# A change to a kernel

A Trainium2 kernel in raw Bass. Each change is traced through the code before it is run; then its result is given, and at the end why.

## The inputs

From the reference program:

~~~python
D_MODEL = 1024
BATCH = 1
SEQ = 512
DEPTH = 2
DEC_BATCH = 8
DEC_SEQ = 8
PAST_LEN = 2048
PAGE_SIZE = 128
N_EVEN = (DEPTH + 1) // 2
N_ODD = DEPTH // 2
EPS = 1e-6
CHUNK = 128
A_W = D_MODEL // 2
A_G = 4
A_C = A_W // A_G
B_W = D_MODEL // 2
HB = 8
NB = B_W // HB
W_LORA = 64
A_LORA = 64
G_LORA = 128
P_B = 3 * B_W + W_LORA + A_LORA + G_LORA
GN_EPS = 64e-5
C_W = D_MODEL // 2
NBLK = 8
BW = C_W // NBLK
CONV_W = 4
LRU_C = 8.0
H_D = 8
HD = 64
N_KV = 2
H_I = 8
D_I = 32
TOPK_MAX = 256
Q_BLOCK = 128
P_D = H_D * HD + 2 * N_KV * HD + H_I * D_I + D_I + H_I
ROPE_THETA = 500000.0
P_EVEN = 2 * A_W + P_B
P_ODD = 2 * C_W + P_D
MEM = 256
XH = 4
XHD = D_MODEL // XH
D_FF = ((8 * D_MODEL // 3 + 255) // 256) * 256
kernel_name = 'hybrid_gmlp_rwkv7_rglru_dsa_decode_step'
~~~

The reference program's inputs, by name, type and shape:

~~~text
x_prompt: float32 [1, 512, 1024]
x_sample: float32 [8, 8, 1024]
mem_prompt: float32 [1, 256, 1024]
state_rwkv: float32 [1, 8, 8, 64, 64]
state_rwkv_shift: float32 [1, 8, 1792]
state_lru_h: float32 [1, 8, 512]
state_lru_conv: float32 [1, 8, 3, 512]
cache_attn_k: float32 [1, 160, 128, 2, 64]
cache_attn_v: float32 [1, 160, 128, 2, 64]
cache_attn_kidx: float32 [1, 160, 128, 32]
cache_mem_k: float32 [2, 8, 256, 4, 256]
cache_mem_v: float32 [2, 8, 256, 4, 256]
page_table: int32 [8, 16]
norm_mix: float32 [2, 1024]
norm_x: float32 [2, 1024]
norm_mem: float32 [2, 1024]
norm_ffn: float32 [2, 1024]
norm_final: float32 [1024]
w_xq: float32 [2, 1024, 1024]
w_xk: float32 [2, 1024, 1024]
w_xv: float32 [2, 1024, 1024]
w_xo: float32 [2, 1024, 1024]
w_ff_gate: float32 [2, 1024, 2816]
w_ff_up: float32 [2, 1024, 2816]
w_ff_down: float32 [2, 2816, 1024]
e_w_in: float32 [1, 1024, 2816]
e_w_out: float32 [1, 1024, 1024]
a_ln_g: float32 [1, 512]
a_ln_b: float32 [1, 512]
a_ws: float32 [1, 4, 128, 128]
a_bs: float32 [1, 4, 128]
b_mu: float32 [1, 1792]
b_w0: float32 [1, 512]
b_wB: float32 [1, 64, 512]
b_a0: float32 [1, 512]
b_aB: float32 [1, 64, 512]
b_gB: float32 [1, 128, 512]
b_kk: float32 [1, 512]
b_ka: float32 [1, 512]
b_rk: float32 [1, 8, 64]
b_gn_g: float32 [1, 512]
b_gn_b: float32 [1, 512]
o_w_in: float32 [1, 1024, 2088]
o_w_out: float32 [1, 1024, 1024]
c_conv_w: float32 [1, 4, 512]
c_conv_b: float32 [1, 512]
c_wx: float32 [1, 8, 64, 64]
c_bx: float32 [1, 512]
c_wa: float32 [1, 8, 64, 64]
c_ba: float32 [1, 512]
c_lambda: float32 [1, 512]
~~~

## The kernel

This version passes the check below. Parts that the changes do not touch are left out, as marked.

~~~python
from contextlib import ExitStack
import numpy as np
import concourse.bass as bass
from concourse import mybir
ALU = mybir.AluOpType
ACT = mybir.ActivationFunctionType
F32 = mybir.dt.float32
I32 = mybir.dt.int32
F32R = mybir.dt.float32r
AX_X = mybir.AxisListType.X
ds = bass.ds
P = 128
D = 1024
KT = D // P
TP, NS, LS = 512, 8, 8
TS = NS * LS
T = TP + TS
HT = T // 2
# ... lines 19 to 28 left out
NCH, CH = 4, 128
RC = 64
NRC = TP // RC
LEVELS = 6
SLOTS = 4
SLOT = 1408
DECAY = float(np.exp(-0.5))
TOPK_P, TOPK_S = 128, 256
LK = PAST + LS
BIG = 1e30
# ... lines 39 to 45 stand in the diff
_n = 0
for _name, _w in (("mix0", 8), ("mix1", 8), ("x0", 8), ("x1", 8), ("mem0", 8), ("mem1", 8), ("ffn0", 8), ("ffn1", 8),
                  ("final", 8), ("ln_g", 4), ("ln_b", 4), ("mu", 14), ("w0", 4), ("a0", 4), ("k_k", 4), ("k_a", 4),
                  ("r_k", 4), ("gn_g", 4), ("gn_b", 4), ("conv_w", 16), ("conv_b", 4), ("bx", 4), ("ba", 4),
                  ("lam", 4)):
    PCOL[_name] = (_n, _w)
    _n += _w
NPAR = _n
def shape_constants():
    c = {}
# ... lines 56 to 90 left out
    c["spread"] = f(e)
# ... lines 92 to 100 left out
    c["seq_cols"] = f(np.broadcast_to((np.arange(64)[None, :] // LS == np.arange(NS)[:, None]).reshape(1, -1),
                                      (P, NS * 64)))
    c["seq_rows"] = f((i[:, None] % 64) // LS == np.arange(NS)[None, :])
    return c
def rotary(head, theta=500000.0):
# ... lines 106 to 108 left out
    pos = np.concatenate([np.arange(TP), np.tile(PAST + np.arange(LS), NS)]).astype(np.float32)
# ... lines 110 to 123 left out
class Chain:
# ... lines 125 to 131 left out
    def enter(self, i, per):
        self.base, self.per, self.k = self.n, per, 0
        self.n = i * per + self.base
    def leave(self, count):
        assert self.k == self.per, (self.k, self.per)
        self.n = self.base + count * self.per
# ... lines 138 to 140 left out
    def __init__(self, src, n_out, kt, per_out=1):
        self.src, self.n_out, self.kt, self.per_out = src, n_out, kt, per_out
# ... lines 143 to 157 left out
def build(nc, a, out):
# ... lines 159 to 161 left out
    def S(name):
        if name not in sems:
            sems[name] = ctx.enter_context(nc.semaphore(name))
        return sems[name]
    with ctx:
# ... lines 167 to 169 left out
        H = sb("H", KT * T)[:, :].rearrange("p (k t) -> p k t", k=KT)
        PJt = sb("PJ", EW_T * T)
        PJ = PJt[:, :].rearrange("p (k t) -> p k t", k=EW_T)
# ... lines 173 to 186 left out
        ps = ctx.enter_context(nc.psum_tensor("ps", [P, 8, 512], F32))
        def C(name):
            o, w = CCOL[name]
            return cst[:, o:o + w]
# ... lines 191 to 193 left out
        def two(ap):
            return ap.rearrange("p (a b) -> p a b", a=2)
        def pair(b):
            return ps[:, b:b + 2, 0:HT]
# ... lines 198 to 215 left out
        def weights_in(sp, g):
            src = a[g.src]
            w = g.kt * P
            for at, k, reps in g.steps():
                def body(it):
                    for j in range(k):
# ... lines 222 to 224 left out
                        sp.dma_start(ring[:, b % SLOTS, 0:w], src[it * SLOTS + (at + j)]).then_inc(S(f"slot{b % SLOTS}"), 16)
# ... lines 226 to 255 left out
        def take(dve, g, dst, add):
            for at, k, reps in g.steps():
                def body(it):
                    for j in range(k):
# ... lines 260 to 266 left out
                        if add:
                            nc.vector.tensor_tensor(d, pair(bank), d, ALU.add).then_inc(S("out_taken"), 1)
                        else:
                            nc.vector.tensor_copy(d, pair(bank)).then_inc(S("out_taken"), 1)
# ... lines 271 to 305 left out
        def high(act, g, it, c):
# ... lines 307 to 310 left out
            nc.scalar.activation(WH[:, c % 2, :], ring[:, b % SLOTS, 0:D], ACT.Copy).then_inc(S("w_high"), 1)
# ... lines 312 to 315 left out
        def split_high(act, g, ready=None, step=None):
            for c in range(2):
                high(act, g, 0, c)
            for k in range(KT):
                if ready:
                    ready(k)
                nc.scalar.activation(HH[:, k, :], H[:, k, :], ACT.Copy).then_inc(S("h_high"), 1)
# ... lines 323 to 337 left out
        def split_take(dve, g, dst=None, add=False, step=None):
            def take_one(it, c):
# ... lines 340 to 342 left out
                if add:
                    nc.vector.tensor_tensor(d, pair(bank), d, ALU.add).then_inc(S("out_taken"), 1)
                else:
                    nc.vector.tensor_copy(d, pair(bank)).then_inc(S("out_taken"), 1)
# ... lines 347 to 356 left out
        def norm_act(act, n, x_ready):
# ... lines 358 to 361 left out
            nc.scalar.activation(two(RMS), pair(4), ACT.Sqrt, bias=eps[:, 0:1], scale=1.0 / D).then_inc(S("norm_root"), 1)
# ... lines 363 to 369 left out
        def norm_dve(dve, n, x_ready, gain, link, g=None):
# ... lines 371 to 396 left out
        def bc(ap, n):
            return ap.unsqueeze(1).broadcast_to([ap.shape[0], n, ap.shape[1]])
        def a_act(act):
# ... lines 400 to 403 left out
            nc.scalar.activation(two(A_MU), pair(6), ACT.Sqrt, bias=eps[:, 0:1], scale=1.0 / AW).then_inc(S("a_root"), 1)
        def column_sums(pe, src, bank, lhsT, n=4):
# ... lines 406 to 431 left out
        def a_dve(dve, link):
# ... lines 433 to 453 left out
            nc.vector.tensor_tensor(H[:, 0:4, 0:TP], A_U[:, :, 0:TP], ps[:, 0:4, :], ALU.mult).then_inc(S("a_out"), 1)
# ... lines 455 to 459 left out
        KI, LC = PJ[:, 0:4, :], PJ[:, 4:8, :]
# ... lines 461 to 474 left out
        TM = carve(2048).rearrange("p (x q n) -> p x q n", x=4, q=4)
        ALt = carve(2560)
        AL = ALt.rearrange("p (l q n) -> p l q n", l=5, q=4)
        MTb, Mb, Yb, Gb, W1, Ub, Sb, AKK = (f4(carve(512)) for _ in range(8))
        ARt = carve(512).rearrange("p (q x n) -> p q x n", q=4, x=2)
        RDc = f4(carve(256))
        PC = carve(4)
        S0 = carve(NS * 256).rearrange("p (b q n) -> p b q n", b=NS, q=4)
        assert at[0] <= 13584, at
        W1b, Ub2, Vb2, Sbb = (f4(ALt[:, n * 512:(n + 1) * 512]) for n in range(4))
        def seqs(ap):
            return ap.rearrange("p k (b t) -> p k b t", b=NS)
        def b_pre_dve(dve, link):
# ... lines 488 to 502 left out
            nc.vector.tensor_copy(SHO[:, :, 0:1], PB[:, :, TP - 1:TP]).then_inc(S("b_shift"), 1)
            nc.vector.tensor_copy(SHO[:, :, 1:9], seqs(PB[:, :, TP:T])[:, :, :, LS - 1]).then_inc(S("b_shift"), 1)
# ... lines 505 to 509 left out
            for k in range(4):
                nc.vector.tensor_tensor_scan(LC[:, k, :], RESET, KD[:, k, :], 0.0, ALU.mult, ALU.add).then_inc(S("b_scan"), 1)
            dve.wait_ge(S("b_sig"), 10)
            dve.wait_ge(S("b_products"), 3)
            nc.vector.tensor_copy(GT, all_banks).then_inc(S("b_gate"), 1)
# ... lines 515 to 526 left out
            nc.vector.tensor_tensor(KD, LC, KD, ALU.subtract).then_inc(S("b_before"), 1)
# ... lines 528 to 534 left out
        all_banks = ps[:, :, 0:HT]
        def b_pre_act(act):
# ... lines 537 to 542 left out
            for k in range(4):
                nc.scalar.activation(two(KD[:, k, :]), pair(2 * k), ACT.Sigmoid, bias=G("w0", k)).then_inc(S("b_sig"), 1)
            act.wait_ge(S("b_products"), 2)
            for k in range(4):
                nc.scalar.activation(two(BI[:, k, :]), pair(2 * k), ACT.Sigmoid, bias=G("a0", k)).then_inc(S("b_sig"), 1)
# ... lines 548 to 552 left out
            nc.scalar.activation(RD, LC, ACT.Exp, scale=-1.0).then_inc(S("b_decay"), 1)
            act.wait_ge(S("b_decay"), 2)
            nc.scalar.activation(LC, LC, ACT.Exp).then_inc(S("b_decay"), 1)
# ... lines 556 to 580 left out
        def banks(b):
            return f4(ps[:, b, :])
        def spread(dst, src, mask=None):
            d = dst.rearrange("p q (h t) -> p q h t", h=2)
            s = src.unsqueeze(2).broadcast_to([P, 4, 2, 64])
            m = heads3.unsqueeze(1).broadcast_to([P, 4, 2, 64]) if mask is None else mask
            return nc.vector.tensor_tensor(d, s, m, ALU.mult)
# ... lines 588 to 600 left out
        def chunk_pe(pe, n, levels, sample):
# ... lines 602 to 618 left out
            for l in range(1, levels):
# ... lines 620 to 627 left out
                for s, qs in enumerate(STREAMS):
# ... lines 629 to 631 left out
                    for j, q in enumerate(range(4)[qs]):
# ... lines 633 to 635 left out
            mm4(6, TM[:, 0], MTb)
            mm4(7, AKK, TM[:, 3]).then_inc(S("c_w1mm"), 1)
# ... lines 638 to 641 left out
            for q in range(4):
                nc.tensor.matmul(banks(4)[:, q, :], W1[:, q, :], Sb[:, q, :], start=True, stop=False)
                mm = nc.tensor.matmul(banks(4)[:, q, :], MTb[:, q, :], Gb[:, q, :], start=False, stop=True)
# ... lines 645 to 647 left out
            for q in range(4):
                o = ps[:, 5, q * 64:(q + 1) * 64]
                nc.tensor.matmul(o, Sb[:, q, :], RDc[:, q, :], start=True, stop=False)
                nc.tensor.matmul(o, Ub[:, q, :], ARt[:, q, 0, :], start=False, stop=False)
                mm = nc.tensor.matmul(o, TM[:, 3, q, :], ARt[:, q, 1, :], start=False, stop=True)
            for q in range(4):
                nc.tensor.matmul(banks(7)[:, q, :], TM[:, 1, q, :], Ub[:, q, :], start=True, stop=False)
                mm = nc.tensor.matmul(banks(7)[:, q, :], TM[:, 2, q, :], TM[:, 3, q, :], start=False, stop=True)
            mm.then_inc(S("c_smm"), 1)
        def chunk_act(act, n, levels, sample):
            act.wait_ge(S("c_turned"), n + 1)
            nc.scalar.activation(TM.rearrange("p x q n -> p x (q n)"), ps[:, 0:4, :], ACT.Copy).then_inc(S("c_tm"), 1)
            for l in range(1, levels):
                for s, qs in enumerate(STREAMS):
                    act.wait_ge(S("c_ymm"), 2 * (5 * n + l) + (s - 1))
                    nc.scalar.activation(Yb[:, qs], stream(3 * s, s), ACT.Copy).then_inc(S("c_y"), 1)
            act.wait_ge(S("c_w1mm"), n + 1)
            nc.scalar.activation(W1, banks(6), ACT.Copy).then_inc(S("c_w1"), 1)
# ... lines 666 to 668 left out
            nc.scalar.activation(KD[:, :, ds(n * 64, 64)], ps[:, 5, 0:256].rearrange("p (q t) -> p q t", q=4),
                                 ACT.Copy).then_inc(S("c_yout"), 1)
        def chunk_pool(pool, n, levels, sample):
            pool.wait_ge(S("c_at"), n + 1)
            for l in range(1, levels):
                nc.gpsimd.tensor_tensor(AL[:, l - 1], AT4, bc(C(f"level{l}"), 4), ALU.mult).then_inc(S("c_level"), 1)
        AT4 = Ub
        def spread_x(x, n, k):
            spread(XB[:, x], (KD, BI, KI, V)[x][:, :, ds(n * 64 + 64 * k, 64)]).then_inc(S("c_spread"), 1)
        def chunk_rest(n, k):
            nc.vector.tensor_copy(RDc, RD[:, :, ds(n * 64 + 64 * k, 64)]).then_inc(S("c_spread"), 1)
            nc.vector.tensor_copy(PC, LC[:, :, ds(n * 64 + (64 * k + 63), 1)].rearrange("p q o -> p (q o)"))\
              .then_inc(S("c_spread"), 1)
        def chunk_dve(dve, n, levels, sample, link):
            strict, incl = (C("strict_s"), C("incl_s")) if sample else (C("strict"), C("incl"))
            dve.wait_ge(S("c_products"), n + 1)
            nc.vector.tensor_tensor(AT4, banks(4), bc(strict, 4), ALU.mult).then_inc(S("c_at"), 1)
            dve.wait_ge(S("c_at"), n + 1)
            link(nc.vector.tensor_tensor(MTb, AT4, bc(C("level0"), 4), ALU.mult))
            nc.vector.tensor_tensor(MTb, bc(C("ident"), 4), MTb, ALU.subtract).then_inc(S("c_mt0"), 1)
            nc.vector.tensor_tensor(AKK, banks(5), bc(strict, 4), ALU.mult).then_inc(S("c_masked"), 1)
            for x in range(2):
                nc.vector.tensor_tensor(ARt[:, :, x, :], banks(6)[:, :, 64 * x:64 * x + 64], bc(incl, 4), ALU.mult)\
                  .then_inc(S("c_masked"), 1)
            dve.wait_ge(S("c_mturned"), n + 1)
            nc.vector.tensor_copy(Mb, banks(7)).then_inc(S("c_m0"), 1)
            for l in range(1, levels):
                if not sample and 2 <= l < 6:
                    spread_x(l - 2, n, 1)
                for s, qs in enumerate(STREAMS):
# ... lines 699 to 702 left out
            nc.vector.tensor_copy(Gb, banks(7)).then_inc(S("c_g"), 1)
            if sample:
                return
            dve.wait_ge(S("c_umm"), n + 1)
            nc.vector.tensor_scalar(Ub, banks(4), -1.0, None, ALU.mult).then_inc(S("c_u"), 1)
            dve.wait_ge(S("c_smm"), n + 1)
            link(nc.vector.tensor_tensor(Sb, Sb, banks(7), ALU.add))
            link(nc.vector.tensor_tensor(Sb, Sb, PC.unsqueeze(2).broadcast_to([P, 4, P]), ALU.mult))
            chunk_rest(n, 1)
        def sample_state_pe(pe):
            pe.wait_ge(S("c_g"), NRC + 1)
            pe.wait_ge(S("c_w1"), NRC + 1)
# ... lines 715 to 766 stand in the diff
            flat = lambda v: v.rearrange("p k (a b) -> p (k a) b", a=2)
            link(nc.vector.scalar_tensor_tensor(flat(KD), all_banks, -1.0 / 64, flat(KD), ALU.mult, ALU.add))
            nc.vector.tensor_tensor(RD, KD, KD, ALU.mult).then_inc(S("b_ysq"), 1)
            dve.wait_ge(S("b_root"), 2)
            link(nc.vector.reciprocal(LC, LC))
            link(nc.vector.tensor_tensor(KD, KD, LC, ALU.mult))
            for k in range(4):
                link(nc.vector.tensor_scalar(KD[:, k, :], KD[:, k, :], G("gn_g", k), G("gn_b", k), ALU.mult, ALU.add))
            for k in range(4):
                nc.vector.scalar_tensor_tensor(LC[:, k, :], R[:, k, :], G("r_k", k), K[:, k, :], ALU.mult, ALU.mult)\
                  .then_inc(S("b_bonus"), 1)
            dve.wait_ge(S("b_products"), 7)
            link(nc.vector.tensor_tensor(flat(RD), all_banks, flat(V), ALU.mult))
            link(nc.vector.tensor_tensor(RD, RD, KD, ALU.add))
            nc.vector.tensor_tensor(RD, RD, GT, ALU.mult).then_inc(S("b_out"), 1)
        def b_post_pe(pe):
            pe.wait_ge(S("c_yout"), NRC + CREDIT)
            pe.wait_ge(S("s_state"), NS)
# ... lines 785 to 789 left out
            head_sums(LC).then_inc(S("b_products"), 1)
        def b_post_act(act):
            act.wait_ge(S("b_products"), 6)
            nc.scalar.activation(LC.rearrange("p k (a b) -> p (k a) b", a=2), all_banks, ACT.Sqrt, bias=eps[:, 1:2],
# ... lines 794 to 830 left out
        def memory_product(pe, g, keys):
            for at, k, reps in g.steps():
# ... lines 833 to 849 left out
                with pe.Fori(0, reps) as it:
# ... lines 851 to 864 left out
        def cross_pool(pool, l):
# ... lines 866 to 870 left out
            with pool.Fori(0, XH) as h:
                n = h + 4 * l
                pool.wait_ge(S("x_logits"), n + CREDIT)
                nc.gpsimd.tensor_copy(XQS, XQ[:, ds(h * 2, 2), 0:TP]).then_inc(S("x_q"), 1)
                for i in range(2):
                    pool.wait_ge(S("y_logits"), h * 2 + max(8 * l + i - 1, 0) + CREDIT)
                    for hh in range(XH):
                        q = XQ[:, 2 * hh:2 * hh + 2, ds(h * (2 * LS) + (TP + i * LS), LS)]
                        nc.gpsimd.tensor_copy(YQZ[i][:, 2 * hh:2 * hh + 2, LS * hh:LS * hh + LS], q).then_inc(S("y_q"), 1)
                pool.wait_ge(S("x_outmm"), n + CREDIT)
                nc.gpsimd.tensor_copy(XVS, MV[:, :, ds(h * XHD, XHD)]).then_inc(S("x_v"), 1)
        def cross_pe(pe, l):
            def x_logits(h, k):
                n = h + (4 * l + k)
                pe.wait_ge(S("x_q"), n + 1)
                pe.wait_ge(S("x_p"), n * 4 + CREDIT)
# ... lines 887 to 892 left out
            def y_logits(h, i):
# ... lines 894 to 896 left out
                pe.wait_ge(S("y_p"), m + CREDIT)
# ... lines 898 to 901 left out
                mm.then_inc(S("y_logits"), 1)
            def turn(h, last):
# ... lines 904 to 920 left out
                mm.then_inc(S("x_outmm"), 1)
# ... lines 922 to 943 left out
        def cross_dve(dve, l, link):
# ... lines 945 to 949 left out
            def y_maxima(h, i):
                m = h * 2 + (8 * l + i)
                dve.wait_ge(S("y_logits"), m + 1 + CREDIT)
# ... lines 953 to 955 left out
            def turn(h, last):
                n = h + 4 * l
                dve.wait_ge(S("x_p"), n * 4 + 4 + CREDIT)
# ... lines 959 to 967 left out
                for i in range(2):
                    m = h * 2 + (8 * l + i)
                    dve.wait_ge(S("y_p"), m + 1 + CREDIT)
# ... lines 971 to 976 left out
                for i in range(2):
# ... lines 978 to 980 left out
                    nc.vector.tensor_copy(H[:, :, ds(h * (2 * LS) + (TP + i * LS), LS)], o).then_inc(S("y_out"), 1)
# ... lines 982 to 987 left out
        def cross_act(act, l):
            def x_exp(h, k):
# ... lines 990 to 992 left out
                for i in range(4):
                    nc.scalar.activation(XP[:, i, :], ps[:, i // 2, (i % 2) * MEM:(i % 2 + 1) * MEM], ACT.Exp,
                                         bias=XST[:, 4 + i:5 + i], scale=XSC, accum_out=XST[:, 8 + i:9 + i])\
                      .then_inc(S("x_p"), 1)
            def y_exp(h, i):
                m = h * 2 + (8 * l + i)
                act.wait_ge(S("y_bias"), m + 1)
                nc.scalar.activation(YP[i], ps[0:32, 6, 0:MEM], ACT.Exp, bias=YST[:, 4 * i + 1:4 * i + 2], scale=XSC,
                                     accum_out=YST[:, 4 * i + 2:4 * i + 3]).then_inc(S("y_p"), 1)
            def turn(h, last):
# ... lines 1003 to 1006 left out
                act.wait_ge(S("x_outmm"), h + (4 * l + 1) + CREDIT)
# ... lines 1008 to 1016 left out
        def gate_step(act, g, l):
            def step(it, c):
                if c % 2 == 0:
                    nc.scalar.activation(two(SGt[:, c // 2 % 2, :]), pair(2 * ((g.o0 + c) % 2)), ACT.Silu).then_inc(S("silu"), 1)
# ... lines 1021 to 1037 left out
        Q1, K1, V1, QI, KW = PJ[:, 8:12, :], PJ[:, 12, :], PJ[:, 13, :], PJ[:, 14:16, :], PJ[:, 16, :]
# ... lines 1039 to 1047 left out
        def c_dve(dve, link):
            taken(G_OIN)(dve)
            dve.wait_ge(S("lru_in"), 16 * 3)
            nc.vector.tensor_copy(CO[:, :, 0:3], XI[:, :, TP - 3:TP]).then_inc(S("l_conv_out"), 1)
            for b in range(NS):
                nc.vector.tensor_copy(CO[:, :, 3 + 3 * b:6 + 3 * b], XI[:, :, TP + LS * b + LS - 3:TP + LS * b + LS])\
                  .then_inc(S("l_conv_out"), 1)
            for k in range(4):
                w = lambda j: G("conv_w", 4 * j + k)
                link(nc.vector.tensor_scalar(XC[:, k, :], XI[:, k, :], w(3), G("conv_b", k), ALU.mult, ALU.add))
                xs = XC[:, k, TP:T].rearrange("p (b t) -> p b t", b=NS)
                xi = XI[:, k, TP:T].rearrange("p (b t) -> p b t", b=NS)
                for j in (2, 1, 0):
                    d = 3 - j
                    for o, i in ((XC[:, k, d:TP], XI[:, k, 0:TP - d]), (xs[:, :, d:LS], xi[:, :, 0:LS - d]),
                                 (xs[:, :, 0:d], LCV[:, k, :, j:3])):
                        nc.vector.scalar_tensor_tensor(o, i, w(j), o, ALU.mult, ALU.add).then_inc(S("l_tap"), 1)
# ... lines 1065 to 1070 left out
            link(nc.vector.tensor_scalar(LR, LU, 2.0, None, ALU.add))
# ... lines 1072 to 1074 left out
            link(nc.vector.tensor_scalar(LP, LR, 1.0 / 17, 1.0 / 15, ALU.mult, ALU.add))
            for c in (13, 11, 9, 7, 5, 3, 1):
                link(nc.vector.tensor_tensor(LP, LP, LR, ALU.mult))
                link(nc.vector.tensor_scalar(LP, LP, 1.0 / c, None, ALU.add))
# ... lines 1079 to 1084 left out
            link(nc.vector.tensor_scalar(TM1, GA, -1.0, 1.0, ALU.mult, ALU.add))
# ... lines 1086 to 1091 left out
            first = seqs(GX[:, :, TP:T])[:, :, :, 0]
            afirst = seqs(CA[:, :, TP:T])[:, :, :, 0]
            link(nc.vector.tensor_tensor(LH0, LH0, afirst, ALU.mult))
            link(nc.vector.tensor_tensor(first, first, LH0, ALU.add))
            link(nc.vector.memset(afirst, 0.0))
            for k in range(4):
                link(nc.vector.tensor_tensor_scan(XC[:, k, :], CA[:, k, :], GX[:, k, :], 0.0, ALU.mult, ALU.add))
            nc.vector.tensor_copy(HO[:, :, 0:1], XC[:, :, TP - 1:TP]).then_inc(S("l_h_out"), 1)
            nc.vector.tensor_copy(HO[:, :, 1:9], seqs(XC[:, :, TP:T])[:, :, :, LS - 1]).then_inc(S("l_h_out"), 1)
            dve.wait_ge(S("l_decay"), 10)
            nc.vector.tensor_tensor(H[:, 0:4, :], XC, GP, ALU.mult).then_inc(S("l_out"), 1)
        def c_act(act):
            taken(G_OIN)(act)
            act.wait_ge(S("l_logs"), 1)
            nc.scalar.activation(LU, LU, ACT.Exp, scale=-1.0).then_inc(S("l_exp"), 1)
            for x, (dst, bias) in enumerate(((GX, "bx"), (GA, "ba"))):
                act.wait_ge(S("l_gates"), x + 1)
                for k in range(4):
                    nc.scalar.activation(two(dst[:, k, :]), pair(2 * k), ACT.Sigmoid, bias=G(bias, k)).then_inc(S("l_sig"), 1)
            act.wait_ge(S("l_logs"), 2)
            act.wait_ge(S("l_sig"), 8)
            for k in range(4):
                nc.scalar.activation(CA[:, k, :], GA[:, k, :], ACT.Exp, scale=LS8[:, k:k + 1]).then_inc(S("l_decay"), 1)
# ... lines 1115 to 1120 stand in the diff
        def c_pe(pe):
            pe.wait_ge(S("l_tap"), 36)
            for x in range(2):
                if x:
                    pe.wait_ge(S("l_sig"), 4)
                for k in range(4):
                    for h in range(2):
                        mm = nc.tensor.matmul(ps[:, 2 * k + h, 0:HT], WXA[:, x, k, :], XC[:, k, h * HT:(h + 1) * HT],
                                              start=True, stop=True)
                mm.then_inc(S("l_gates"), 1)
        ROT = H[:, 4:8, :]
        RT = PJ[:, 17:21, :]
# ... lines 1133 to 1155 left out
        QG = carve(512)
        DST = carve(16)
        assert at[0] <= 13600, at
        KS = [PJt[:, 2048 * i:2048 * (i + 1)] for i in range(2)]
        VS = [PMt[:, 2048 * i:2048 * (i + 1)].rearrange("p (g d) -> p g d", g=NPG) for i in range(2)]
        flat = lambda v: v.rearrange("p k (a b) -> p (k a) b", a=2)
        def d_rope_pe(pe):
            pe.wait_ge(S("l_sig"), 8)
            for k in range(4):
# ... lines 1165 to 1171 stand in the diff
                    mm = nc.tensor.matmul(ps[:, o + h, 0:HT], lhsT, src[:, h * HT:(h + 1) * HT], start=True, stop=True)
            mm.then_inc(S("d_rot"), 1)
            pe.wait_ge(S("d_roped"), 2)
            for h in range(2):
                mm = nc.tensor.matmul(ps[:, h, 0:HT], C("rotrep")[0:32, :], KW[0:32, h * HT:(h + 1) * HT], start=True, stop=True)
            mm.then_inc(S("d_rot"), 1)
            for j in range(4):
                nc.tensor.transpose(ps[:, 2, j * P:(j + 1) * P], V1[:, j * P:(j + 1) * P], C("ident"))
                nc.tensor.transpose(ps[:, 3, j * P:(j + 1) * P], KW[:, j * P:(j + 1) * P], C("ident"))
            for b in range(NS):
                nc.tensor.transpose(ps[0:LS, 4 + b // 4, (b % 4) * P:(b % 4 + 1) * P], V1[:, TP + b * LS:TP + (b + 1) * LS], C("ident"))
            nc.tensor.matmul(ps[0:TS, 6, 0:TS], C("spread")[32:40, :], KW[32:40, TP:T], start=True, stop=True)
            for h in range(8):
# ... lines 1185 to 1197 stand in the diff
            link(nc.vector.tensor_tensor(K1, K1, ROT[:, 0, :], ALU.mult))
            link(nc.vector.tensor_tensor(K1, K1, RT[:, 0, :], ALU.add))
            for k in range(2):
                link(nc.vector.tensor_tensor(two(RT[:, 1 + k, :]), pair(2 + 2 * k), two(ROT[:, 3, :]), ALU.mult))
            link(nc.vector.tensor_tensor(QI, QI, bc(ROT[:, 2, :], 2), ALU.mult))
            link(nc.vector.tensor_tensor(QI, QI, RT[:, 1:3, :], ALU.add))
            nc.vector.tensor_tensor(two(KR), pair(6), two(ROT[:, 2, :]), ALU.mult).then_inc(S("d_roped"), 1)
            dve.wait_ge(S("d_roped"), 2)
            dve.wait_ge(S("d_rot"), 3)
            link(nc.vector.tensor_tensor(two(RT[:, 0, :]), pair(0), two(ROT[:, 3, :]), ALU.mult))
            link(nc.vector.tensor_tensor(KR, KR, RT[:, 0, :], ALU.add))
            dve.wait_ge(S("d_rot"), 4)
# ... lines 1210 to 1215 left out
            nc.vector.scalar_tensor_tensor(WSA, ps[0:TS, 6, 0:TS], iw, C("same_t")[0:TS], ALU.mult, ALU.mult).then_inc(t, 1)
            nc.vector.tensor_copy(QIS, ps[0:32, 7, :].rearrange("p (h b t) -> p b h t", h=8, b=NS)).then_inc(t, 1)
            dve.wait_ge(t, 5)
            nc.vector.tensor_tensor(WSB, bc(WSA, NS), seq_cols[0:TS], ALU.mult).then_inc(t, 1)
            dve.wait_ge(t, 6)
        blocks = [(i, h) for i in range(1, 4) for h in range(8)]
        def d_score_pe(pe):
            pe.wait_ge(S("d_ready"), 6)
            for n, (i, h) in enumerate(blocks):
                if n >= 2:
                    pe.wait_ge(S("i_relu"), n - 1)
                r = slice(32 * (h % 4), 32 * (h % 4) + 32)
                nc.tensor.matmul(ps[:, n % 2, 0:(i + 1) * P], QI[r, h // 4, i * P:(i + 1) * P], KR[r, 0:(i + 1) * P],
                                 start=True, stop=True).then_inc(S("i_dot"), 1)
        def d_score_act(act):
            for n, (i, h) in enumerate(blocks):
# ... lines 1232 to 1235 left out
        def d_score_dve(dve, link):
            link(nc.vector.tensor_copy(MB[:, 0, 0:P], C("causal")))
            for n, (i, h) in enumerate(blocks):
# ... lines 1239 to 1241 left out
                if h:
                    dve.wait_ge(S("i_sum"), n)
                    ins = nc.vector.scalar_tensor_tensor(m, RL[n % 2][:, 0:w], WI[:, i, h:h + 1], m, ALU.mult, ALU.add)
# ... lines 1245 to 1247 left out
                if h == 7:
                    dve.wait_ge(S("i_sum"), n + 1)
                    link(nc.vector.tensor_tensor(MB[:, i, i * P:w], MB[:, i, i * P:w], C("causal"), ALU.add))
            with dve.Fori(0, TOPK_P // 8) as r:
# ... lines 1252 to 1259 left out
            for i in range(1, 4):
                m = MB[:, i, 0:(i + 1) * P]
                link(nc.vector.tensor_scalar(m, m, TAKEN, BIG, ALU.is_equal, ALU.mult))
                nc.vector.tensor_scalar(m, m, -BIG, None, ALU.add).then_inc(S("mask"), 1)
            dve.wait_ge(S("mask"), 3)
        def d_prompt_pool(pool):
            pool.wait_ge(S("d_ready"), 6)
            with pool.Fori(0, 4) as g:
                pool.wait_ge(S("p_logits"), g * 4 + CREDIT)
                nc.gpsimd.tensor_copy(QG, Q1[:, ds(g, 1), 0:TP].rearrange("p o t -> p (o t)")).then_inc(S("p_q"), 1)
        def d_prompt_pe(pe):
            def logits(g, i):
# ... lines 1272 to 1275 left out
                for v in range(2):
                    r = slice(64 * v, 64 * v + 64)
# ... lines 1278 to 1304 left out
        def d_prompt_dve(dve, link):
# ... lines 1306 to 1312 left out
            with dve.Fori(0, 4) as g:
                link.enter(g, 4 * 2)
                for i in range(4):
# ... lines 1316 to 1330 left out
                    dst = H[:, ds(g + 4, 1), i * P:w].rearrange("p o t -> p (o t)")
                    nc.vector.tensor_copy(dst, ps[:, 4, 0:P]).then_inc(S("p_out"), 1)
            link.leave(4)
            link(nc.vector.tensor_scalar(SS, SS, TAKEN, BIG, ALU.is_equal, ALU.mult))
            nc.vector.tensor_scalar(SS, SS, -BIG, None, ALU.add).then_inc(S("mask"), 1)
        def d_prompt_act(act):
            with act.Fori(0, 4) as g:
                for i in range(4):
# ... lines 1339 to 1345 left out
                    nc.scalar.activation(PTP[:, :, 0:w], ps[:, 2:4, 0:w], ACT.Copy).then_inc(S("p_pt"), 1)
        def pages_in(sp):
# ... lines 1348 to 1351 left out
            def ki(b, i, again):
                if again:
                    sp.wait_ge(S("t_chunk"), b * 5 + (5 * i - 5))
                for g in range(NPG):
                    sp.dma_start(KS[i][0:32, g * PAGE:(g + 1) * PAGE],
                                 a["pool_ki"][ds(page(b, i, g), 1)].rearrange("o d n -> (o d) n")).then_inc(S(f"pages{i}"), 16)
            def kv(b, i, again):
# ... lines 1359 to 1366 left out
                for g, pg in enumerate(numbers):
                    sp.dma_start(VS[i][:, g, :], a["pool_v"][ds(pg, 1)].rearrange("o n d -> (o n) d")).then_inc(S(f"pv{i}"), 16)
# ... lines 1369 to 1381 left out
        def d_index_pool(pool):
            nc.gpsimd.memset(WSs, 0.0).then_inc(S("zeroed"), 1)
            pool.wait_ge(S("zeroed"), 3)
            with pool.Fori(0, NS) as b:
# ... lines 1386 to 1388 left out
                nc.gpsimd.tensor_copy(KNb, KR[0:32, ds(b * LS + TP, LS)]).then_inc(S("t_copy"), 1)
                nc.gpsimd.tensor_copy(WSs[:, 0:TS], WSB[:, ds(b, 1), :].rearrange("p o t -> p (o t)")).then_inc(S("t_copy"), 1)
        def d_index_pe(pe):
            pe.wait_ge(S("i_relu"), len(blocks))
            def add(b, i, c, first):
# ... lines 1394 to 1396 left out
                nc.tensor.matmul(ps[:, 2 + c, 0:w], WSs, RL[k % 2][0:TS, 0:w], start=first, stop=True,
                                 skip_group_check=True).then_inc(S("t_sum"), 1)
# ... lines 1399 to 1435 left out
        def d_index_dve(dve, link):
            dve.wait_ge(S("t_sum"), 5 * NS + CREDIT)
            nc.vector.tensor_copy(SS[:, 0:PAST].rearrange("p (c n) -> p c n", c=4), ps[0:TS, 2:6, :]).then_inc(S("d_ready"), 1)
            nc.vector.tensor_tensor(SS[:, PAST:LK], ps[0:TS, 6, 0:LS], C("causal_n")[0:TS], ALU.add).then_inc(S("d_ready"), 1)
            dve.wait_ge(S("d_ready"), 8)
        def d_sample_pool(pool):
            nc.gpsimd.memset(QB, 0.0).then_inc(S("zeroed"), 1)
            pool.wait_ge(S("zeroed"), 4)
            with pool.Fori(0, NS) as b:
                pool.wait_ge(S("u_logits"), b + CREDIT)
                for v in range(2):
                    r = slice(64 * v, 64 * v + 64)
                    nc.gpsimd.tensor_copy(QB[r, 32 * v:32 * v + 32].rearrange("p (g t) -> p g t", g=4),
                                          Q1[r, :, ds(b * LS + TP, LS)]).then_inc(S("u_copy"), 1)
                nc.gpsimd.tensor_copy(MRb, C("mask_rows")[0:TS, ds(b * 64, 64)]).then_inc(S("u_copy"), 1)
                pool.wait_ge(S("u_outmm"), b + CREDIT)
                nc.gpsimd.tensor_copy(VNb, VN[:, ds(b, 1), :].rearrange("p o d -> p (o d)")).then_inc(S("u_copy"), 1)
# ... lines 1453 to 1488 left out
        def d_sample_dve(dve, link):
            st = lambda j, n=1: DST[0:TS, j:j + n]
            def maxima(b, k):
                dve.wait_ge(S("u_logits"), b + (k + 1) + CREDIT)
                nc.vector.tensor_reduce(st(0), ps[0:TS, 0:4, :], mybir.AxisListType.XY, ALU.max).then_inc(S("u_max"), 1)
                nc.vector.tensor_reduce(st(1), ps[0:TS, 4, 0:LS], AX_X, ALU.max).then_inc(S("u_max"), 1)
                dve.wait_ge(S("u_max"), b * 2 + (2 * k + 2))
                link(nc.vector.tensor_tensor(st(2), st(0), st(1), ALU.max))
                nc.vector.tensor_scalar(st(3), st(2), -0.125, None, ALU.mult).then_inc(S("u_bias"), 1)
            def rest(b, last):
# ... lines 1499 to 1501 left out
                nc.vector.tensor_scalar(ZS, ZS, st(7), None, ALU.mult).then_inc(S("u_normed"), 1)
# ... lines 1503 to 1534 left out
        def _(sp):
# ... lines 1536 to 1539 left out
            def cache_in(l):
# ... lines 1541 to 1545 left out
                for h in range(1, XH):
                    for i in range(2):
                        sp.wait_ge(S("y_logits"), h * 2 + (8 * l + i - 1) + CREDIT)
# ... lines 1549 to 1563 left out
        def _(pool):
            nc.gpsimd.memset(ones[:, :], 1.0).then_inc(S("consts_set"), 1)
            for name in CREDITED:
                pool.sem_inc(S(name), CREDIT)
            for j, v in enumerate((EPS, GN_EPS, 1e-12)):
# ... lines 1569 to 1572 left out
            for dst, name in ((WS, "ws"), (WSS, "wss"), (BS, "bs"), (BSS, "bss")):
                pool.dma_start(dst, a[name]).then_inc(S("a_in"), 16)
            for dst, name in ((LORA, "lora"), (SH0, "sh0"), (RESET, "reset"), (S0, "s0")):
                pool.dma_start(dst, a[name]).then_inc(S("b_in"), 16)
# ... lines 1577 to 1579 left out
            pool.dma_start(out["cv"], A_V[:, :, TP:T]).then_inc(S("cv_stored"), 16)
            with pool.Fori(0, NRC) as n:
# ... lines 1582 to 1585 left out
            pool.wait_ge(S("s_state"), NS)
            pool.dma_start(out["rs"], S0).then_inc(S("b_stored"), 16)
            for hh in range(2):
                r = slice(64 * hh, 64 * hh + 64)
                pool.dma_start(out["rp"][hh], Sb[r, :, r]).then_inc(S("b_stored"), 16)
            pool.wait_ge(S("b_stored"), 64)
            for l in range(2):
# ... lines 1593 to 1595 left out
                cross_pool(pool, l)
                pool.dma_start(out["mk"][l], MK).then_inc(S("m_stored"), 16)
                pool.dma_start(out["mv"][l], MV).then_inc(S("m_stored"), 16)
                pool.wait_ge(S("m_stored"), 32 * (l + 1))
                if l == 1:
                    break
                taken(G_OIN)(pool)
                for dst, name in ((WXA, "wxa"), (LH0, "lh0"), (LCV, "lcv")):
                    pool.dma_start(dst, a[name]).then_inc(S("lru_in"), 16)
                pool.dma_start(ROT, a["rot"]).then_inc(S("rotary_in"), 16)
# ... lines 1606 to 1611 stand in the diff
                pool.dma_start(out["k"], K1).then_inc(S("d_stored"), 16)
                pool.dma_start(out["ki"], KR[0:32]).then_inc(S("d_stored"), 16)
                d_index_pool(pool)
                d_prompt_pool(pool)
                d_sample_pool(pool)
                pool.wait_ge(S("c_stored"), 32)
                pool.wait_ge(S("d_stored"), 48)
                pool.wait_ge(S("u_out"), 2 * NS + CREDIT)
            normed(pool, 6)
            pool.dma_start(out["y"], H).then_inc(S("y_stored"), 16)
# ... lines 1622 to 1624 left out
        def _(pe):
# ... lines 1626 to 1633 left out
            with pe.Fori(0, NRC) as n:
# ... lines 1635 to 1664 left out
        def _(act):
# ... lines 1666 to 1671 left out
            with act.Fori(0, NRC) as n:
# ... lines 1673 to 1756 left out
def kernel(**i):
# ... lines 1758 to 1839 left out
    rows = lambda v: v.swapaxes(0, 1).reshape(-1, *v.shape[2:])
# ... lines 1841 to 1843 left out
    state = lambda s: s.reshape(2, 64, -1, 4, 64).transpose(2, 3, 0, 4, 1).reshape(1, -1, 8, 64, 64)
# ... lines 1845 to 1855 left out
~~~

## The check

Each version is built for the chip and then run in the instruction-level simulator with its race detector on. The run must end, and the outputs must be finite and agree with the reference within bounds. A version can fail by a data race, a semaphore race, a deadlock, NaN or inf, wrong values, a read of memory that it has not written, or a refusal by the build. The simulator fills memory that was never written with NaN and refuses most reads of bytes that still belong to an earlier tile.

## Change 1, to the kernel above

~~~diff
--- before.py
+++ after.py
@@ -39,7 +39,7 @@
 TAKEN = -3e38
 EW_T, OW_T = 22, 17
 CREDIT = 1
-CREDITED = ("c_yout", "s_read", "s_smm", "x_outmm", "y_logits", "x_p", "y_p",
+CREDITED = ("c_yout", "x_outmm", "y_logits", "x_p", "y_p",
             "y_out", "x_out", "x_turned", "silu", "p_logits", "p_masked", "p_pt", "p_out",
             "p_turned", "p_outmm", "t_sum", "u_outmm", "u_exp", "u_out", "u_turned", "u_logits", "x_logits")
 PCOL = {}
@@ -715,52 +715,71 @@
             for q in range(4):
                 nc.tensor.matmul(ps[:, q, 0:P], MTb[:, q, :], Gb[:, q, :], start=True, stop=True)
                 nc.tensor.matmul(ps[:, 4 + q, 0:64], TM[:, 3, q, :], ARt[:, q, 1, :], start=True, stop=True)
-            with pe.Fori(0, NS) as b:
-                pe.wait_ge(S("s_operands"), b * 2 + 2)
-                for q in range(4):
-                    nc.tensor.matmul(ps[:, q, 0:P], W1b[:, q, :], Sbb[:, q, :], start=False, stop=True,
-                                     skip_group_check=True)
-                    mm = nc.tensor.matmul(ps[:, 4 + q, ds(b * LS, LS)], Sbb[:, q, :], RDc[:, q, ds(b * LS, LS)],
-                                          start=False, stop=True, skip_group_check=True)
-                mm.then_inc(S("s_read"), 1)
+            with pe.Fori(0, NS // 2) as b2:
+                for i, (w, st) in enumerate(READ):
+                    b = b2 * 2
+                    pe.wait_ge(S("s_operands"), b * 2 + (2 * i + 2))
+                    for q in range(4):
+                        nc.tensor.matmul(ps[:, q, 0:P], w[:, q, :], st[:, q, :], start=False, stop=True,
+                                         skip_group_check=True)
+                        mm = nc.tensor.matmul(ps[:, 4 + q, ds(b * LS + i * LS, LS)], st[:, q, :], RDc[:, q, ds(b * LS + i * LS, LS)],
+                                              start=False, stop=True, skip_group_check=True)
+                    mm.then_inc(S("s_read"), 1)
             pe.wait_ge(S("c_u"), NRC + 1)
             for q in range(4):
                 mm = nc.tensor.matmul(ps[:, 4 + q, 0:64], Ub[:, q, :], ARt[:, q, 0, :], start=False, stop=True,
                                       skip_group_check=True)
             mm.then_inc(S("s_ymm"), 1)
-            with pe.Fori(0, NS) as b:
-                pe.wait_ge(S("s_rows"), b * 2 + 2)
-                for q in range(4):
-                    nc.tensor.matmul(banks(0)[:, q, :], TM[:, 1, q, :], Ub2[:, q, :], start=True, stop=False)
-                    mm = nc.tensor.matmul(banks(0)[:, q, :], TM[:, 2, q, :], Vb2[:, q, :], start=False, stop=True)
-                mm.then_inc(S("s_smm"), 1)
+            with pe.Fori(0, NS // 2) as b2:
+                for i, (u, v) in enumerate(WRITE):
+                    pe.wait_ge(S("s_rows"), b2 * 4 + (2 * i + 2))
+                    for q in range(4):
+                        nc.tensor.matmul(banks(i)[:, q, :], TM[:, 1, q, :], u[:, q, :], start=True, stop=False)
+                        mm = nc.tensor.matmul(banks(i)[:, q, :], TM[:, 2, q, :], v[:, q, :], start=False, stop=True)
+                    mm.then_inc(S("s_smm"), 1)
+        READ = [(W1b, Sbb), (Ub2, Vb2)]
+        WRITE = [(Ub2, Vb2), (W1b, Sbb)]
         def sample_state_dve(dve, link):
+            def operands(b, i):
+                w, st = READ[i]
+                m = seq_cols[:, ds(b + i, 1), :].broadcast_to([P, 8, 64])
+                nc.vector.tensor_tensor(w.rearrange("p q (h t) -> p (q h) t", h=2), W1.rearrange("p q (h t) -> p (q h) t", h=2),
+                                        m, ALU.mult).then_inc(S("s_operands"), 1)
+                spread(st, S0[:, ds(b + i, 1), :, :].rearrange("p o q n -> p (o q) n")).then_inc(S("s_operands"), 1)
+            def rows(b, i):
+                row = C("seq_rows")[:, ds(b + i, 1)]
+                for dst, src in zip(WRITE[i % 2], (Ub, TM[:, 3])):
+                    nc.vector.tensor_scalar(dst, src, row, None, ALU.mult).then_inc(S("s_rows"), 1)
+            def state(b, i):
+                dve.wait_ge(S("s_smm"), b + (i + 1))
+                sb_ = S0[:, ds(b + i, 1), :, :].rearrange("p o q n -> p (o q) n")
+                for hh in range(2):
+                    r = slice(64 * hh, 64 * hh + 64)
+                    link(nc.vector.tensor_tensor(sb_[r], sb_[r], banks(i)[r, :, 64 * hh:64 * hh + 64], ALU.add))
+                end = LC[:, :, ds(b * LS + (TP + LS - 1 + i * LS), 1)].broadcast_to([P, 4, 64])
+                nc.vector.tensor_tensor(sb_, sb_, end, ALU.mult).then_inc(S("s_state"), 1)
             dve.wait_ge(S("c_w1"), NRC + 1)
-            with dve.Fori(0, NS) as b:
-                dve.wait_ge(S("s_read"), b + CREDIT)
-                m = seq_cols[:, ds(b, 1), :].broadcast_to([P, 8, 64])
-                nc.vector.tensor_tensor(W1b.rearrange("p q (h t) -> p (q h) t", h=2), W1.rearrange("p q (h t) -> p (q h) t", h=2),
-                                        m, ALU.mult).then_inc(S("s_operands"), 1)
-                spread(Sbb, S0[:, ds(b, 1), :, :].rearrange("p o q n -> p (o q) n")).then_inc(S("s_operands"), 1)
-            dve.wait_ge(S("s_read"), NS + CREDIT)
+            for i in range(2):
+                operands(0, i)
+            with dve.Fori(1, NS // 2) as b2:
+                for i in range(2):
+                    dve.wait_ge(S("s_read"), b2 * 2 + (i - 1))
+                    operands(b2 * 2, i)
+            dve.wait_ge(S("s_read"), NS)
             nc.vector.tensor_scalar(Ub, ps[:, 0:4, 0:P], -1.0, None, ALU.mult).then_inc(S("c_u"), 1)
             dve.wait_ge(S("c_u"), NRC + 1)
+            rows(0, 0)
             dve.wait_ge(S("s_ymm"), 1)
             link(nc.vector.tensor_copy(KD[:, :, TP:T], ps[:, 4:8, 0:64]))
-            with dve.Fori(0, NS) as b:
-                link.enter(b, 2)
-                dve.wait_ge(S("s_smm"), b + CREDIT)
-                row = C("seq_rows")[:, ds(b, 1)]
-                nc.vector.tensor_scalar(Ub2, Ub, row, None, ALU.mult).then_inc(S("s_rows"), 1)
-                nc.vector.tensor_scalar(Vb2, TM[:, 3], row, None, ALU.mult).then_inc(S("s_rows"), 1)
-                dve.wait_ge(S("s_smm"), b + 1 + CREDIT)
-                sb_ = S0[:, ds(b, 1), :, :].rearrange("p o q n -> p (o q) n")
-                for hh in range(2):
-                    r = slice(64 * hh, 64 * hh + 64)
-                    link(nc.vector.tensor_tensor(sb_[r], sb_[r], banks(0)[r, :, 64 * hh:64 * hh + 64], ALU.add))
-                end = LC[:, :, ds(b * LS + (TP + LS - 1), 1)].broadcast_to([P, 4, 64])
-                nc.vector.tensor_tensor(sb_, sb_, end, ALU.mult).then_inc(S("s_state"), 1)
-            link.leave(NS)
+            with dve.Fori(0, NS // 2 - 1) as b2:
+                link.enter(b2, 4)
+                for i in range(2):
+                    rows(b2 * 2, i + 1)
+                    state(b2 * 2, i)
+            link.leave(NS // 2 - 1)
+            rows(NS - 2, 1)
+            state(NS - 2, 0)
+            state(NS - 2, 1)
         seq_cols = C("seq_cols").rearrange("p (b t) -> p b t", b=NS)
         def b_post_dve(dve, link):
             dve.wait_ge(S("b_products"), 5)
@@ -1115,6 +1134,8 @@
             act.wait_ge(S("l_decay"), 4)
             for k in range(4):
                 nc.scalar.activation(GA[:, k, :], GA[:, k, :], ACT.Tanh, scale=LS8[:, k:k + 1]).then_inc(S("l_decay"), 1)
+            act.wait_ge(S("d_rot"), 1)
+            nc.scalar.activation(flat(RT), all_banks, ACT.Copy).then_inc(S("q_roped"), 1)
             act.wait_ge(S("l_logs"), 3)
             nc.scalar.activation(GA, GA, ACT.Sqrt).then_inc(S("l_decay"), 1)
             nc.scalar.activation(GP, GP, ACT.Gelu_apprx_tanh).then_inc(S("l_decay"), 1)
@@ -1165,7 +1186,7 @@
                 for h in range(2):
                     mm = nc.tensor.matmul(ps[:, 2 * k + h, 0:HT], C("rot64"), Q1[:, k, h * HT:(h + 1) * HT], start=True, stop=True)
             mm.then_inc(S("d_rot"), 1)
-            pe.wait_ge(S("d_roped"), 1)
+            pe.wait_ge(S("q_roped"), 1)
             for o, lhsT, src in ((0, C("rot64"), K1), (2, C("rot32"), QI[:, 0, :]), (4, C("rot32"), QI[:, 1, :]),
                                  (6, C("rep32")[0:32, :], KW[0:32, :])):
                 for h in range(2):
@@ -1185,13 +1206,15 @@
                 mm = nc.tensor.matmul(ps[0:32, 7, h * TS:(h + 1) * TS], C("ident")[:, 32 * (h % 4):32 * (h % 4) + 32],
                                       QI[:, h // 4, TP:T], start=True, stop=True)
             mm.then_inc(S("d_rot"), 1)
+        def d_rope_pool(pool):
+            pool.wait_ge(S("rotary_in"), 16)
+            pool.wait_ge(S("q_roped"), 1)
+            nc.gpsimd.tensor_tensor(Q1, Q1, bc(ROT[:, 0, :], 4), ALU.mult).then_inc(S("q_roped"), 1)
+            nc.gpsimd.tensor_tensor(RT, RT, bc(ROT[:, 1, :], 4), ALU.mult).then_inc(S("q_roped"), 1)
+            pool.wait_ge(S("q_roped"), 3)
+            nc.gpsimd.tensor_tensor(Q1, Q1, RT, ALU.add).then_inc(S("d_roped"), 1)
         def d_rope_dve(dve, link):
             dve.wait_ge(S("rotary_in"), 16)
-            dve.wait_ge(S("d_rot"), 1)
-            for k in range(4):
-                link(nc.vector.tensor_tensor(two(RT[:, k, :]), pair(2 * k), two(ROT[:, 1, :]), ALU.mult))
-            link(nc.vector.tensor_tensor(Q1, Q1, bc(ROT[:, 0, :], 4), ALU.mult))
-            nc.vector.tensor_tensor(Q1, Q1, RT, ALU.add).then_inc(S("d_roped"), 1)
             dve.wait_ge(S("d_roped"), 1)
             dve.wait_ge(S("d_rot"), 2)
             link(nc.vector.tensor_tensor(two(RT[:, 0, :]), pair(0), two(ROT[:, 1, :]), ALU.mult))
@@ -1606,6 +1629,7 @@
                 pool.wait_ge(S("l_conv_out"), 1 + NS)
                 pool.dma_start(out["conv"], CO).then_inc(S("c_stored"), 16)
                 pool.dma_start(out["v"], V1).then_inc(S("d_stored"), 16)
+                d_rope_pool(pool)
                 pool.wait_ge(S("l_h_out"), 2)
                 pool.dma_start(out["h"], HO).then_inc(S("c_stored"), 16)
                 pool.wait_ge(S("d_ready"), 6)
~~~

### Trace

1. The hunks in order.
 - `CREDITED` loses `s_read` and `s_smm`.
 - `sample_state_pe`: both `Fori(0, NS)` loops become `Fori(0, NS // 2)` with two unrolled sequences. Operands come from `READ`/`WRITE`; the second loop writes banks 0 and 1.
 - `sample_state_dve`: helpers `operands`, `rows`, `state`; two operand pairs are prefetched and the rows run one sequence ahead. Semaphores are `s_operands`, `s_read`, `s_rows`, `s_smm`, `s_state`.
 - `c_act`: a copy of all eight banks to `RT`, waiting on `d_rot` 1 and incrementing the new `q_roped`.
 - `d_rope_pe`: waits on `q_roped` 1 instead of `d_roped` 1.
 - `d_rope_pool`: new; three Pool ops on `Q1`, `RT`, `ROT`.
 - `d_rope_dve`: loses the query part and its `d_rot` 1 wait.
 - Pool block: calls `d_rope_pool` after the `out["v"]` DMA is issued.

2. Credits. `s_read` starts at 0. The DVE wait is `b2 * 2 + (i - 1)`, with `b2` from 1 to 3. Trip 1 gives 1, 2; trip 2 gives 3, 4; trip 3 gives 5, 6; then `NS` = 8. PE raises it once per sequence, 8 in all. `s_smm` is awaited at `b + (i + 1)`: 1, 2, ... 6 in the loop and 7, 8 in the tail, again one increment per sequence. Every printed wait on either name was rewritten without `CREDIT`, so the counts agree.

3. Read loop. Sequence j = 2·b2 + i uses `READ[i]`. DVE issues `operands(0, 0)` and `operands(0, 1)`, so `s_operands` reaches 4. PE waits at `b * 2 + (2 * i + 2)` with b = 2·b2: 2, 4 on trip 0; 6, 8 on trip 1; 14, 16 on the last. That is 2(j+1) each time.
 Could DVE overwrite `W1b` while PE reads it? Sequence 2 writes `W1b`/`Sbb` after `s_read` >= 1, and that increment sits on the last matmul of sequence 0. The Trainium skill's TensorE page says matmuls complete in program order, so the earlier seven are finished too. Sequence 3 writes `Ub2`/`Vb2` after 2. Both overwrites are closed.

4. `Ub2` and `Vb2` are now written before the reads finish, in `ALt` columns 512 to 1535. Is any `AL` level still in use there? `W1b` and `Sbb` lie in the same tensor, and all four follow `dve.wait_ge(S("c_w1"), NRC + 1)`. `c_w1` follows `c_w1mm`, an increment on a PE matmul issued after the level matmuls, and those need the Pool's level products. Whether another engine reads `AL` later lies in left-out lines; the printed chain covers PE and Pool.

5. Column indices: `ds(b * LS + i * LS, LS)` gives 0 and 8 on trip 0, 48 and 56 on the last, inside the 64 columns. `operands` uses `ds(b + i, 1)`, at most 7. `spread` to `Vb2` has the same [P, 4, 128] shape as `Sbb`.

6. Write loop. DVE order: rows 0; then trip 0 runs rows 1, state 0, rows 2, state 1; trip 1 rows 3, state 2, rows 4, state 3; trip 2 rows 5, state 4, rows 6, state 5; tail rows 7, state 6, state 7. `rows(b2*2, 2)` picks `WRITE[0]` and row b+2. PE waits at `b2 * 4 + (2 * i + 2)`: 2, 4, ... 16, which is 2(j+1). `WRITE[j % 2]` matches PE's `WRITE[i]`, and the tail's `rows(NS - 2, 1)` is row 7 in `WRITE[1]`.
 Is a buffer rewritten too early? Rows j+1 reuses the buffers of j-1, and state j-1 before it waits `s_smm` >= j. For the first use, rows 0 and rows 1 follow `s_read` >= 8, so every read matmul is over. No cycle either: matmul j needs rows j, which needs only matmul j-2.

7. PSUM banks. PE's matmul j+2 rewrites bank j % 2. It waits for rows j+2, issued after state j. The bank reads in state j are wrapped in `link`, whose body is left out; the neighbouring dependent instructions with no other wait indicate that it waits for each. Also, VectorE is FIFO. While DVE reads bank 0, PE writes bank 1, a different bank, so no collision.
 Rows 0 now precedes the `KD` copy, so PE may write bank 0 while DVE reads banks 4 to 7: disjoint. `Ub`'s read of banks 0 to 3 ended before rows 0, by `c_u` >= `NRC + 1`.
 Each q group has its own start and closes before the next start, so the cleared bits hurt nothing.

8. Chain count: `link.enter(b2, 4)`; a trip has two `state` calls with two links each, which is 4. `leave(3)` adds 12 and the tail adds 4, giving 16, as the old 8·2 did. The assertion in `leave` holds.

9. Query rope, PSUM side. `d_rope_pe` waits `l_sig` 8, writes banks 0 to 7, and raises `d_rot` to 1. ACT waits on that, copies `all_banks` ([P, 8, 288]) to `flat(RT)` (four rows of 576 as eight of 288), and raises `q_roped` to 1. That is 2304 elements, under ScalarE's 4K for PSUM. PE overwrites the banks only after `q_roped` 1. `flat` is a name in `build` bound before the engine bodies call `c_act`, as its definition beside `VS` shows.

10. Deadlock: ACT now depends on PE between Tanh and Sqrt. PE's `d_rot` 1 needs `l_sig` 8, which ACT raised earlier. DVE's `l_logs` 3 does not depend on the new copy, since its Tanh input was issued before it. Pool waits `rotary_in` (its own DMA), then `q_roped` 1. DVE waits `d_roped` 1 after `c_dve`; Pool reaches its add without needing `l_h_out`, which comes after the call. No cycle shows, though the PE block's call order is left out.

11. Pool ops. All operands are SBUF, so PSUM is not touched. `Q1` times cos starts after `q_roped` 1, after PE finished reading `Q1`. The two products raise it to 3, and the add waits for 3, satisfying the skill's warning about consecutive Pool instructions. Each op stays on its own partitions. PE's wait for 1 can be met only by ACT, because Pool's increments follow it.
 `RT[:, 0, :]` is rewritten by DVE after `d_roped` 1, the completion of the add. DVE then raises it to 2, so the later wait at 2 keeps its meaning. `ROT` is only read by both engines; its overwriting in `d_prompt_dve` comes after DVE passed `d_roped` 1.

12. The early write of `RT` (`PJ` rows 17 to 20): ACT fills it while `c_dve` still runs, where the removed DVE code filled it in `d_rope_dve`. Does a temporary of `c_dve` (`TM1`, `GX`, `CA`, `XC`) share those rows? The printed projections end at row 16 (`KW`), `OW_T` = 17. The definitions of the temporaries are left out, so this is not closed by a printed line. `KS` ends at column 4096, below `Q1` at 4608, so page loads miss both.

13. Weighing. Counts, buffers and banks of the sample loops close. Values are unchanged, since the rope computes the same products after an exact copy. The riskiest new access is ACT's write of `RT` during `c_dve`; `pe.wait_ge(S("q_roped"), 1)` and Pool's waits close its PSUM and reader sides, and only an unseen alias could spoil it, as a data race. The forecast is a pass.

Verdict before the run: it passes the check (chance of passing: 77 in 100).

### Result

The version passed the check.

## Why change 1 passed

A near version failed with a data race:

~~~text
RaceCondition: Single-core race (core 0)
WRITE(PJ) without proper synchronization with prior op READ(PJ) which is Pool instruction #128, but this WRITE is only synchronized with Pool instructions through #117.
Prior Instruction I-3331 :  PL TensorTensor wait:S[q_roped]>=3 out=[dt.float32@PJ_set+4608:[[12672, 128], [1, 2304]]] in=[dt.float32@PJ_set+4608:[[12672, 128], [1, 2304]], dt.float32@PJ_set+9792:[[12672, 128], [1, 2304]]] op=AluOpType.add  update:S[d_roped]++1
[cut]
~~~

From that version to this one:

~~~diff
--- before.py
+++ after.py
@@ -1216,4 +1216,5 @@
         def d_rope_dve(dve, link):
             dve.wait_ge(S("rotary_in"), 16)
+            dve.wait_ge(S("d_roped"), 1)
             dve.wait_ge(S("d_rot"), 2)
             link(nc.vector.tensor_tensor(two(RT[:, 0, :]), pair(0), two(ROT[:, 1, :]), ALU.mult))
~~~

The tightest place is row 0 of `RT`. The change moves the last query add, `nc.gpsimd.tensor_tensor(Q1, Q1, RT, ALU.add)`, from the vector engine to Pool, and the vector engine then overwrites `RT[:, 0, :]` with the key product. Before the change both stood on one engine, with `dve.wait_ge(S("d_roped"), 1)` between them. Now that same wait is the cross-engine edge: the add raises `d_roped` to 1 on completion, so the write starts after Pool has read `RT`.

The near version differs only by lacking that line. Its message names the Pool add as the prior READ of `PJ`: it waits on `q_roped` 3, reads `PJ_set+9792` (17 × 576, the start of `RT`) and updates `d_roped`. The later write was ordered with Pool only through #117, not #128. The message cuts off the writer; likely it is the `RT[:, 0, :]` product. `d_rot` 2 cannot stand in for the wait, because PE now goes on after `q_roped` 1, raised by ScalarE before Pool starts.

The rule comes from the message and the code: a write must be ordered after another engine's read of the same bytes.

In the sample loops, `s_read` and `s_smm` guard each buffer's reuse two sequences later.

On a chip. No chip run of this version is shown, and a pass in the simulator leaves that open.

The trace in hindsight. The deciding step is 11: "`RT[:, 0, :]` is rewritten by DVE after `d_roped` 1, the completion of the add." That is the edge the near version lacks. Step 13 ranked the ScalarE write of `RT` during `c_dve` as riskiest instead; the run reports no race there, so the alias doubt of step 12 is settled for the simulator. The counts recomputed hold: waits 1 to 6 and 8 on `s_read`, 16 on `s_rows`, 12 + 4 links. 

Step 4 (other readers of `AL`), step 7 (`link`, guessed from its neighbours), step 10 (PE's call order) and step 12 rested on left-out lines; the pass bears them out in the simulator only.

To carry over. When an elementwise step moves to another engine, check every later write to its scratch operand for a wait on the moved instruction's completion; a wait on a third engine released earlier does not order it.
